# A change to a kernel

A Trainium2 kernel in raw Bass. Each change is traced through the code before it is run; then its result is given, and at the end why.

## The inputs

From the reference program:

~~~python
D_MODEL = 1024
BATCH = 1
SEQ = 512
DEPTH = 2
DEC_BATCH = 8
DEC_SEQ = 8
PAST_LEN = 512
PAGE_SIZE = 128
HEAD_DIM = 64
NSA_HEADS = D_MODEL // (2 * HEAD_DIM)
NSA_KV = 2
NSA_QPG = NSA_HEADS // NSA_KV
NSA_WIDTH = NSA_HEADS * HEAD_DIM
NSA_KV_WIDTH = NSA_KV * HEAD_DIM
CMP_LEN = 32
CMP_STRIDE = 16
CMP_HIDDEN = 2 * HEAD_DIM
SEL_LEN = 64
N_SELECT = 16
WINDOW = 512
NSA_CHUNK = 64
FORCE_SCORE = 1e9
RWKV_HEADS = D_MODEL // (2 * HEAD_DIM)
RWKV_WIDTH = RWKV_HEADS * HEAD_DIM
DECAY_LORA = 64
AAA_LORA = 64
GATE_LORA = 128
RWKV_PROJ = 3 * RWKV_WIDTH + DECAY_LORA + AAA_LORA + GATE_LORA
NSA_PROJ = NSA_WIDTH + 6 * NSA_KV_WIDTH + 3 * NSA_HEADS
EVEN_PROJ = NSA_PROJ + RWKV_PROJ
MIX_WIDTH = NSA_WIDTH + RWKV_WIDTH
CONV_WIDTH = D_MODEL
CONV_K = 3
D_FF = ((8 * D_MODEL // 3 + 255) // 256) * 256
FFN_CONV_K = 3
NUM_BUCKETS = 32
MAX_DISTANCE = 128
N_EVEN = (DEPTH + 1) // 2
N_ODD = DEPTH // 2
RMS_EPS = 1e-6
GN_EPS = 64e-5
~~~

The reference program's inputs, by name, type and shape:

~~~text
x_prompt: float32 [1, 512, 1024]
x_sample: float32 [8, 8, 1024]
cache_cmp_kv: float32 [40, 1, 128, 2, 2, 64]
cache_slc_kv: float32 [40, 1, 128, 2, 2, 64]
cache_win_kv: float32 [8, 1, 512, 2, 2, 64]
state_rwkv_wkv: float32 [8, 1, 8, 64, 64]
state_rwkv_shift: float32 [8, 1, 1792]
state_conv: float32 [8, 1, 2, 1024]
state_ffn_conv: float32 [8, 2, 2, 2816]
page_table: int32 [8, 4]
norm_mix: float32 [2, 1024]
norm_ffn: float32 [2, 1024]
rel_bias: float32 [32, 8]
w_in_even: float32 [1, 1024, 3096]
w_out_even: float32 [1, 1024, 1024]
q_norm: float32 [1, 64]
k_norm: float32 [1, 3, 64]
phi_pe: float32 [1, 2, 32, 64]
phi_w1: float32 [1, 2, 32, 64, 128]
phi_w2: float32 [1, 2, 128, 64]
rwkv_mu: float32 [1, 1792]
rwkv_w0: float32 [1, 512]
rwkv_w2: float32 [1, 64, 512]
rwkv_a0: float32 [1, 512]
rwkv_a2: float32 [1, 64, 512]
rwkv_g2: float32 [1, 128, 512]
rwkv_kk: float32 [1, 512]
rwkv_ka: float32 [1, 512]
rwkv_rk: float32 [1, 8, 64]
rwkv_ln_w: float32 [1, 512]
rwkv_ln_b: float32 [1, 512]
w_in_odd: float32 [1, 1024, 3072]
conv_w: float32 [1, 3, 1024]
w_out_odd: float32 [1, 1024, 1024]
ffn_up: float32 [2, 1024, 5632]
ffn_conv: float32 [2, 3, 2816]
ffn_down: float32 [2, 2816, 1024]
~~~

## The kernel

This version passes the check below. Parts that the changes do not touch are left out, as marked.

~~~python
import concourse.bass as bass
from concourse import mybir
import numpy as np
import math
from contextlib import ExitStack
F32 = mybir.dt.float32
F32R = mybir.dt.float32r
I32 = mybir.dt.int32
ALU = mybir.AluOpType
ACT = mybir.ActivationFunctionType
AX = mybir.AxisListType
D = 1024
KT = D // 128
TP = 512
NB, TS = 8, 8
NS = NB * TS
T = TP + NS
# ... lines 18 to 21 left out
HD = 64
NH = 8
# ... lines 24 to 26 left out
SLAB = 2048
# ... lines 28 to 30 left out
FLOOR = -1e25
# ... lines 32 to 34 left out
RVL = 1168
RV0 = 638
BTW = 1040
# ... lines 38 to 87 left out
def build(nc, a, o, k):
# ... lines 89 to 91 left out
    def at(name, shape, dt, offset):
        names[0] += 1
        return nc.alloc_sbuf_tensor_at(f"{name}_{names[0]}", shape, dt, offset=offset)
# ... lines 95 to 111 left out
    with ctx:
# ... lines 113 to 126 left out
        R = base[0]
        END = nc.sbuf_usable_end
        class Region:
            def __init__(self, start):
                self.at = start + (-start) % 32
            def take(self, name, shape, dt=F32):
                size = 4 * int(np.prod(shape[1:]))
                t = at(name, shape, dt, self.at)
                self.at += size + (-size) % 32
                assert self.at <= END, (name, self.at - END)
                return t
        ps = ctx.enter_context(nc.psum_tensor("ps", [128, 8, 512], F32))
        rv_dram = nc.dram_tensor("rv", (NH, RVL), F32, kind="Internal").ap()
        gate_dram = nc.dram_tensor("gates", (NS, 24), F32, kind="Internal").ap()
# ... lines 141 to 147 left out
        def stage(n, kts, width, src):
            st = dict(base=n_slabs[0], n=n, kts=kts, width=width, src=src, before=tuple(bank_uses))
# ... lines 150 to 175 left out
        def slab_source(st, p, q, m):
            if st is st_odd:
                return cols(w_in_odd, 0, KT, (D, 2 * D, 0)[q % 3] + 256 * (p * (m // 3) + q // 3), 256)
            if st["n"] in (12, 10) and st is not st_odd:
                return st["src"](p * (m // 2) + q // 2, side=q % 2)
            return st["src"](p * m + q)
# ... lines 182 to 202 left out
        def split_lo(pool, st, p, q, m):
# ... lines 204 to 206 left out
            pool.tensor_tensor(slab_view(wlo[slot], st), slab_view(raw[slot], st),
                               slab_view(whi[slot], st).bitcast(F32), ALU.subtract).then_inc(w_lo_ready, 1)
# ... lines 209 to 220 left out
        def products(pe, st, p, q, m, bank, xs, xhi, xlo, ready=None, between=None):
# ... lines 222 to 226 left out
            for j in range(W // 128):
                if between is not None and j == 1:
                    between(pe)
                for t in range(st["kts"]):
# ... lines 231 to 233 left out
                    for n, (w, x) in enumerate(((whi, xhi), (whi, xlo), (wlo, xhi))):
                        for half in range(2):
                            last = pe.matmul(ps[:, bank + 2 * j + half, 0:HT], w[slot][:, c:c + 128],
                                             x[:, xs + t, half * HT:(half + 1) * HT],
                                             start=(t == 0 and n == 0), stop=(t == st["kts"] - 1 and n == 2))
            last.then_inc(slab_done, 1)
        dve_chain, act_chain, pool_chain = Chain(sem("dve_chain")), Chain(sem("act_chain")), Chain(sem("pool_chain"))
# ... lines 241 to 256 left out
        dr = Region(R)
# ... lines 258 to 268 left out
        mr = Region(G0)
# ... lines 270 to 275 left out
        def residual(st, hhi, hlo, gain=None, first=None):
# ... lines 277 to 320 left out
            def vector(dve):
                if first and "dve" in first:
                    first["dve"](dve)
                for g in range(n):
# ... lines 325 to 337 left out
                    for f in range(J * g, J * g + J):
                        dve.wait_ge(u_hi, s0 + f + 1)
                        dve.scalar_tensor_tensor(hlo_d[:, f, :], xT[:, f, :], vec[:, gain + f:gain + f + 1],
                                                 hhi_d[:, f, :].bitcast(F32), ALU.mult, ALU.subtract).then_inc(u_lo, 1)
# ... lines 342 to 350 left out
        def rms_statistic(squared):
# ... lines 352 to 355 left out
            def sums(pe):
                pe.wait_ge(sq_added, 8 * n + 8)
                for half in range(2):
                    last = pe.matmul(ps[:, 6 + half, 0:HT], ones[:, :], sq_sum[:, half * HT:(half + 1) * HT], start=True, stop=True)
# ... lines 360 to 365 left out
            def dve_part(dve):
# ... lines 367 to 370 left out
                dve_chain(dve, dve.reciprocal(rstd_d[:, 0:TP], std_d[:, 0:TP]))
                dve_chain(dve, dve.reciprocal(in_y(rstd_d), std_d[:, TP:T].rearrange("p (b t) -> p b t", b=NB)))
                if squared:
                    dve_chain(dve, dve.tensor_tensor(rstd2_d[:, 0:YW], rstd_d[:, 0:YW], rstd_d[:, 0:YW], ALU.mult))
# ... lines 375 to 383 left out
        def convolve(dve, y, ext, w):
            dve_chain(dve, dve.tensor_scalar(y[:, 0:YW], ext[:, 0:YW], w(0), None, ALU.mult))
            dve_chain(dve, dve.scalar_tensor_tensor(y[:, 0:YW], ext[:, 1:1 + YW], w(1), y[:, 0:YW], ALU.mult, ALU.add))
# ... lines 387 to 390 left out
        def ffn_up(l, st, f0, rms, pads=False):
# ... lines 392 to 403 left out
            def gpsimd(pool):
                for i in range(pairs):
# ... lines 406 to 410 left out
                    for j in range(2):
                        pool.wait_ge(g_hi_ready, t0 + 2 * i + j + 1)
                        pool.tensor_tensor(glo[:, 2 * i + j, :], gf[j][:, :], ghi[:, 2 * i + j, :].bitcast(F32), ALU.subtract).then_inc(g_lo_ready, 1)
# ... lines 414 to 429 left out
            def vector(dve):
                if pads:
# ... lines 432 to 435 left out
                    dve_chain(dve, dve.memset(rstd[:, :], 1.0))
# ... lines 437 to 468 left out
        def conv_in(rms):
# ... lines 470 to 485 left out
            def gpsimd(pool):
                for i, h in HALVES:
# ... lines 488 to 498 left out
                    for j in range(2):
                        tt = tile(i, h, j)
                        pool.wait_ge(g_hi_ready, t0 + tt + 1)
                        pool.tensor_tensor(mlo[:, tt, :], gf[j][:, :], mhi[:, tt, :].bitcast(F32), ALU.subtract).then_inc(g_lo_ready, 1)
# ... lines 503 to 562 left out
        def dense(recurrence, mix):
# ... lines 564 to 578 left out
            with nc.Block() as block:
                @block.sync
                def _(sp):
                    for part in parts:
                        part["sync"](sp)
                @block.scalar
                def _(act):
                    for part in parts:
                        part["act"](act)
                @block.gpsimd
                def _(pool):
                    for part in parts:
                        part["pool"](pool)
                @block.tensor
                def _(pe):
                    for part in parts:
                        part["pe"](pe)
                @block.vector
                def _(dve):
                    for part in parts:
                        part["dve"](dve)
        def store_all():
            reg = Region(R)
# ... lines 602 to 605 left out
            with nc.Block() as block:
                @block.tensor
                def _(pe):
                    for n, (src, r, _) in enumerate(new_states):
                        if n >= 4:
                            pe.wait_ge(st_ev, n - 3)
                        pe.transpose(ps[0:r, n % 4, 0:128], src, ident[:, :]).then_inc(st_t, 1)
# ... lines 613 to 622 left out
                def _(act):
                    for n, (src, r, _) in enumerate(new_states):
# ... lines 625 to 649 left out
                    sp.wait_ge(y_out, 80)
                    sp.wait_ge(st_out_sem, stores[0])
        def even_mixer():
            reg = Region(R)
            hhi, hlo = reg.take("h_hi", [128, KT, TPAD], F32R), reg.take("h_lo", [128, KT, TPAD], F32R)
            MIX = reg.at
            mixf = reg.take("mixf", [128, KT, T])
            ZQ = reg.at
            zq = reg.take("zq", [128, 5, W_NSA])
            E0 = reg.at
            def products_tok(pe, st, p, q, m, before=None):
                g = st["base"] + p * m + q
                slot = (st["base"] + q) % 2
                wait_banks(pe, st, p, q, m)
                pe.wait_ge(w_lo_ready, g + 1)
                W = st["width"]
                for tok in range(5):
                    out = ps[:, 4 * (q % 2) + tok // 2, 256 * (tok % 2):256 * (tok % 2) + W]
                    if before is not None:
                        before(tok)
                    for t in range(KT):
                        for n, (w, x) in enumerate(((whi, hhi), (whi, hlo), (wlo, hhi))):
                            last = pe.matmul(out, x[:, t, 128 * tok:128 * tok + 128], w[slot][:, t * W:t * W + W],
                                             start=(t == 0 and n == 0), stop=(t == KT - 1 and n == 2))
                last.then_inc(slab_done, 1)
            def take_tok(dve, st, p, q, m, c0):
                g = st["base"] + p * m + q
                W, b = min(st["width"], W_NSA - c0), 4 * (q % 2)
                dve.wait_ge(slab_done, g + 1)
                dve.tensor_copy(zq[:, 0:4, bass.ds(c0, W)].rearrange("p (b u) c -> p b u c", u=2),
                                ps[:, b:b + 2, :].rearrange("p b (u c) -> p b u c", u=2)[:, :, :, 0:W])
                dve.tensor_copy(zq[:, 4, bass.ds(c0, W)], ps[:, b + 2, 0:W]).then_inc(banks_free[q % 2], 1)
            w_slots = nc.sbuf_base + (-nc.sbuf_base) % 64
            RAW0, WHI0, WHI1, WLO0, WLO1 = (w_slots + 4 * SLAB * n for n in (0, 2, 3, 4, 5))
            assert st_rw["base"] == 6
            r = Region(E0)
            kcT = r.take("kcT", [128, 288])
            vc = r.take("vc", [128, 3, 128])
            gs = r.take("gate_s", [128, 4, 3])
            gp = r.take("gate_p", [128, 5, 24])
# ... lines 690 to 698 stand in the diff
            KTc = r.take("segT", [128, 2, 8, 290])
            S = [r.take("seg", [128, 16, 256]), at("seg", [128, 16, 256], F32, RAW0)]
# ... lines 701 to 711 stand in the diff
            kcn = rm.take("kcn", [128, 3, 128])
            pe_rows = rm.take("pe_rows", [16, 2, 128])
            gains = rm.take("gains", [128, 3, HD])
            w2 = rm.take("phi_w2", [128, 2, HD])
            gain_c = rm.take("gain_c", [128, HD])
            peT = rm.take("peT", [128, 2, 16])
            relb = rm.take("rel_bias", [NBK, NH])
            pe_bias = rm.take("pe_bias", [128, 2])
            kcs = rm.take("kcs", [128, 3, 2])
            assert rm.at <= MIX + 4 * 4 * T
            r = Region(TB)
            onehot, masked = r.take("onehot", [NBK, RVL]), r.take("masked", [NH, RVL])
            r = Region(TB)
            qsq = r.take("q_sq", [128, 5, 8, HD])
            rv = r.take("rv_sb", [NH, RVL])
            ksq = r.take("k_sq", [128, 5, 2, HD])
            assert r.at <= TB + 4 * 2 * 8 * 290
            XIN0 = TB + 4 * 2 * 8 * 290
            xin = [at("x_in", [128, D], F32, XIN0 + 4 * D * n) for n in range(4)] + [at("x_in", [128, D], F32, EQ)]
            xs = [at("x_scaled", [128, D], F32, ZQ + 4 * D * n) for n in range(5)]
            xsq = at("x_square", [128, D], F32, ZQ + 4 * D * 5)
            hf = [at("hf", [128, 4, 128], F32, MIX + 4 * 4 * T + 2048 * n) for n in range(4)]
            rm = Region(MIX)
            gain_row, gain0 = rm.take("gain_row", [KT, 128]), rm.take("gain_mix", [128, KT])
            xss, xrs = rm.take("x_sum_sq", [128, 5]), rm.take("x_rstd", [128, 5])
            assert rm.at <= MIX + 2304
            row_at = [EQ + 4 * D + 512 * n for n in range(8)] + [E0 + 512 * n for n in range(4)]
            rows = [at("rows_vec", [V_ROWS, 128], F32, row_at[0]), at("rows_f0", [66, 128], F32, row_at[1]),
                    at("rows_f1", [66, 128], F32, row_at[2]), at("rows_conv", [128, 128], F32, row_at[3])]
            rows_st = [[at(f"rows_st{l}{n}", [88, 128], F32, row_at[4 + 4 * l + n]) for n in range(4)] for l in range(2)]
            jobs = [(rows[0], V_ROWS, vec[:, :]), (rows[1], 66, ffnw[:, 0, :, :]), (rows[2], 66, ffnw[:, 1, :, :]),
                    (rows[3], 128, convst[:, :, :, :])]
            for l in range(2):
                for n in range(4):
                    jobs.append((rows_st[l][n], 88, ffnst[:, l, 2 * n:2 * n + 2, :, :]))
            widths = (128, 128, 128, 128, NS)
            job_place = lambda n: ps[:, (3, 7)[(n // 4) % 2], 128 * (n % 4):128 * (n % 4) + jobs[n][1]]
            x_in = [sem(f"x_in{t}") for t in range(5)]
            ident_in, gain_in, gain_ps, gain_sb, cleared = (sem(x) for x in ("ident_in", "gain_in", "gain_ps", "gain_sb", "cleared"))
            xt_ps, xt_sb, ss_ready, ss_taken, std_ready, rs_ready, xs_ready = (sem(x) for x in (
# ... lines 752 to 758 left out
            hid_done, hid_ready, c_done, peb_ps, peb_ready, kc_ready, kc_t = (sem(x) for x in (
                "hid_done", "hid_ready", "c_done", "peb_ps", "peb_ready", "kc_ready", "kc_t"))
# ... lines 761 to 770 left out
            def load_pages(sp, st):
                for b in range(16):
                    page = sp.value_load(pt[0:1, 16 * st + b:16 * st + b + 1], min_val=0, max_val=n_pool - 1)
                    src = a["cache_cmp_kv"][bass.ds(page, 1), 0].rearrange("o (m j) k g d -> (o m) j (k g d)", j=16)
                    sp.dma_start(S[st][8 * b:8 * b + 8, :, :], src).then_inc(s_in[st], 16)
            def regroup(copy, eng, n, g, done):
                kv, st = n // 3, n % 3
                rws = rows_of[st]
                if st < 2:
                    eng.wait_ge(s_in[st], 256)
                    src = S[st][0:rws, :, 128 * kv + 64 * g:128 * kv + 64 * g + 64]
                else:
                    eng.wait_ge(s2_in[kv], 16)
                    src = S2[kv][:, :, 64 * g:64 * g + 64]
                if n >= 1:
                    eng.wait_ge(seg_t, 4 * n - 2 + 2 * g)
                copy(segr[0:rws, g, :, :], src).then_inc(done, 1)
# ... lines 788 to 808 left out
            def head_sums(dve, gi):
                z, sq, nh, s0 = head_view(gi)
                dve.wait_ge(n_sq, gi + 1)
                dve_chain(dve, dve.tensor_reduce(rs[:, :, s0:s0 + nh], sq[:, :, :, :], AX.X, ALU.add))
                dve.tensor_scalar(rs[:, :, s0:s0 + nh], rs[:, :, s0:s0 + nh], 1.0 / HD, EPS, ALU.mult, ALU.add).then_inc(n_ms, 1)
            def head_scale(dve, gi):
                z, sq, nh, s0 = head_view(gi)
                dve.wait_ge(n_std, gi + 1)
                dve_chain(dve, dve.reciprocal(rs[:, :, s0:s0 + nh], rs[:, :, s0:s0 + nh]))
                if gi == 0:
                    dve_chain(dve, dve.tensor_scalar(rs[:, :, 0:8], rs[:, :, 0:8], HD ** -0.5, None, ALU.mult))
                dve_chain(dve, dve.tensor_tensor(z, z, rs[:, :, s0:s0 + nh].rearrange("p t (h o) -> p t h o", o=1).to_broadcast([128, 5, nh, HD]), ALU.mult))
# ... lines 821 to 828 left out
            with nc.Block() as block:
                @block.sync
                def _(sp):
# ... lines 832 to 837 left out
                    sp.dma_start(pt[:, :], a["page_table"].rearrange("(o b) n -> o (b n)", o=1)).then_inc(pt_in, 16)
# ... lines 839 to 843 left out
                    def row_load(dst, src):
                        sp.dma_start(dst, src).then_inc(small_in, 16)
# ... lines 846 to 868 left out
                    def bcast(dst, src, off, n):
                        sp.dma_start(dst, bass.AP(src.tensor, off, [[0, 128], [1, n]])).then_inc(n_in, 16)
# ... lines 871 to 889 left out
                def _(act):
# ... lines 891 to 918 left out
                    def tables_taken(lo, hi):
                        for n in range(lo, hi):
                            act.wait_ge(small_t, 4 * (n // 4) + 4)
                            act.copy(flat(jobs[n][2]), job_place(n)).then_inc(small_ev, 1)
# ... lines 923 to 932 left out
                def _(pe):
                    pe.wait_ge(ident_in, 16)
                    def halves_of(n, src, done):
                        t, c, w = n // 2, n % 2, widths[n // 2]
                        for q in range(4):
                            last = pe.transpose(ps[:, 4 + n % 4, 128 * q:128 * q + w], src[t][0:w, (4 * c + q) * 128:(4 * c + q + 1) * 128], ident[0:w, 0:w])
# ... lines 939 to 963 left out
                    def table_rows(lo, hi):
                        pe.wait_ge(small_in, 16 * (11 + 2 + 1 + 16))
                        for n in range(lo, hi):
                            if n >= 8:
                                pe.wait_ge(small_ev, 4)
                            pe.transpose(job_place(n), jobs[n][0][:, :], ident[0:jobs[n][1], 0:jobs[n][1]]).then_inc(small_t, 1)
# ... lines 970 to 988 left out
                def _(dve):
# ... lines 990 to 1009 left out
                    def low(n):
                        t, c, w = n // 2, n % 2, widths[n // 2]
                        dve.wait_ge(h_hi_ready, n + 1)
                        dve.tensor_tensor(hlo[:, 4 * c:4 * c + 4, 128 * t:128 * t + w], hf[n % 4][:, :, 0:w],
                                          hhi[:, 4 * c:4 * c + 4, 128 * t:128 * t + w].bitcast(F32), ALU.subtract).then_inc(h_lo_ready, 1)
# ... lines 1015 to 1048 left out
            with nc.Block() as block:
                @block.sync
                def _(sp):
                    sp.wait_ge(raw_out, 16 * 9)
                    for kv in range(2):
                        src = o["cmp_p"][0, 0, :, kv].rearrange("(m j) g d -> m j (g d)", j=16)
                        sp.dma_start(S2[kv][:, :, :], src).then_inc(s2_in[kv], 16)
# ... lines 1056 to 1058 left out
                    for grp in range(4):
                        for s2 in range(2):
                            src = bass.AP(gate_dram.tensor, (2 * grp + s2) * TS * 24, [[3, NH], [24, TS], [1, 3]])
                            sp.dma_start(gs[64 * s2:64 * s2 + 64, grp, :], src).then_inc(gate_in, 16)
                    sp.wait_ge(hid_done, 2)
# ... lines 1064 to 1066 left out
                def _(pe):
# ... lines 1068 to 1090 left out
                    def segments(n):
                        rws = rows_of[n % 3]
                        for u in range(4):
# ... lines 1094 to 1104 left out
                            for jj in range(4):
                                src = segr[0:rws, gg, 2 * (j0 + jj):2 * (j0 + jj) + 2, :].rearrange("p j d -> p (j d)")
                                last = pe.transpose(ps[:, e % 4, 128 * jj:128 * jj + rws], src, ident[0:rws, 0:rws])
                            last.then_inc(seg_t, 1)
                    def hidden(kv):
# ... lines 1110 to 1115 left out
                        for gg in range(2):
# ... lines 1117 to 1119 left out
                            last.then_inc(hid_done, 1)
# ... lines 1121 to 1149 left out
                    for n, c0 in enumerate((768, 1024)):
# ... lines 1151 to 1153 left out
                    for n, c0 in enumerate((768, 1024)):
# ... lines 1155 to 1158 left out
                def _(act):
# ... lines 1160 to 1170 left out
                    def taken(n, u):
                        e, gg, j0, rws = 4 * n + u, u // 2, 4 * (u % 2), rows_of[n % 3]
                        act.wait_ge(seg_t, e + 1)
                        if n == 3:
                            act.wait_ge(hid_done, 2)
                        act.copy(KTc[:, gg, j0:j0 + 4, 128 * (n % 3):128 * (n % 3) + rws],
                                 ps[:, e % 4, :].rearrange("p (j n) -> p j n", j=4)[:, :, 0:rws]).then_inc(ev_a, 1)
                    def hidden(kv):
# ... lines 1179 to 1182 left out
                        for gg in range(2):
                            act.wait_ge(hid_done, 2 * kv + gg + 1)
# ... lines 1185 to 1206 left out
                    for n in range(2):
                        act.wait_ge(q_t, 6 + n)
                        for g in range(2):
                            for half in range(2):
                                last = act.copy(k_mv[n][0][g][64 * half:64 * half + 64, :], ps[64 * g:64 * g + 64, n, :])
                        last.then_inc(q_ev, 1)
                @block.vector
                def _(dve):
# ... lines 1215 to 1220 left out
                    for n in range(4):
                        dve.wait_ge(q_ev, n + 1)
                        for g in range(2):
                            last = dve.tensor_tensor(q_st[g][64:128, n, :], ps[64 * g:64 * g + 64, n, :], q_st[g][0:64, n, :].bitcast(F32), ALU.subtract)
# ... lines 1225 to 1228 left out
                                               ps[64 * g:64 * g + 64, 4, 0:256].rearrange("p (h s t) -> p s h t", h=4, s=NB))
                    last.then_inc(q_lo, 1)
                    dve.memset(KTc[:, 0, :, 288:290], 0.0)
                    dve.memset(KTc[:, 1, 0:7, 288:290], 0.0)
                    head_scale(dve, 2)
                    def taken(n, u):
                        e, gg, j0, rws = 4 * n + u, u // 2, 4 * (u % 2), rows_of[n % 3]
                        dve.wait_ge(seg_t, e + 1)
                        if n == 3:
                            dve.wait_ge(hid_done, 2)
                        dve.tensor_copy(KTc[:, gg, j0:j0 + 4, 128 * (n % 3):128 * (n % 3) + rws],
                                        ps[:, e % 4, :].rearrange("p (j n) -> p j n", j=4)[:, :, 0:rws]).then_inc(ev_d, 1)
                    for n in range(6):
                        taken(n, 0)
                        taken(n, 2)
                        if n < 5:
                            regroup(dve.tensor_copy, dve, n + 1, 1, seg_d)
                        if n == 3:
                            dve.wait_ge(kc_sq, 1)
                            dve.tensor_reduce(kcs[:, 0:2, :], kcn[:, 0:2, :].rearrange("p n (g d) -> p n g d", g=2), AX.X, ALU.add)
                            dve_chain(dve, dve.tensor_reduce(kcs[0:32, 2, :], kcn[0:32, 2, :].rearrange("p (g d) -> p g d", g=2), AX.X, ALU.add))
                            dve.tensor_scalar(kcs[:, 0:2, :], kcs[:, 0:2, :], 1.0 / HD, EPS, ALU.mult, ALU.add)
                            dve.tensor_scalar(kcs[0:32, 2, :], kcs[0:32, 2, :], 1.0 / HD, EPS, ALU.mult, ALU.add).then_inc(kc_ms, 1)
                            dve.wait_ge(kc_sq, 2)
                            dve.reciprocal(kcs[:, 0:2, :], kcs[:, 0:2, :])
                            dve_chain(dve, dve.reciprocal(kcs[0:32, 2, :], kcs[0:32, 2, :]))
                            def scaled(rr, lo, hi):
                                nn = hi - lo
                                out = kcn[0:rr, lo:hi, :].rearrange("p n (g d) -> p (n g) d", g=2)
                                src = ps[0:rr, 6, 128 * lo:128 * hi].rearrange("p (n d) -> p n d", d=HD)
                                fac = kcs[0:rr, lo:hi, :].rearrange("p n (g o) -> p (n g) o", o=1).to_broadcast([rr, 2 * nn, HD])
                                dve_chain(dve, dve.tensor_tensor(out, src, fac, ALU.mult))
                                gn = gain_c[0:rr, :].rearrange("p (o d) -> p o d", o=1).to_broadcast([rr, 2 * nn, HD])
                                return dve.tensor_tensor(out, out, gn, ALU.mult)
                            scaled(128, 0, 2).then_inc(kc_ready, 1)
                            scaled(32, 2, 3).then_inc(kc_ready, 1)
                            dve.wait_ge(kc_ready, 2)
                            dve.nop().then_inc(kc_taken, 1)
                        if n == 4:
# ... lines 1268 to 1279 stand in the diff
                            for half in range(2):
                                rows = slice(64 * half, 64 * half + 64)
                                last = dve.tensor_tensor(k_mv[n][1][g][rows, :], ps[64 * g:64 * g + 64, n, :], k_mv[n][0][g][rows, :].bitcast(F32), ALU.subtract)
                    dve.wait_ge(q_t, 8)
                    for n in range(2):
                        last = dve.tensor_copy(kNew[n][:, :], ps[:, 2, 64 * n:64 * n + 64])
                    dve.wait_ge(c_done, 2)
                    dve.tensor_copy(vc[:, 0:2, :], ps[:, 6, 0:256].rearrange("p (a b) -> p a b", a=2))
                    dve.tensor_copy(vc[0:32, 2, :], ps[0:32, 6, 256:384]).then_inc(vc_done, 1)
            r = Region(E2)
            onat = r.take("onat", [128, 4, 512])
            BT = [r.take("BT", [128, BTW]) for _ in range(2)]
            sS = [r.take("s_slc", [128, TP]) for _ in range(2)]
            sW = [r.take("s_win", [128, TP]) for _ in range(2)]
            sC = [r.take("s_cmp", [128, 32]) for _ in range(2)]
            PTs = r.take("PTs", [128, 4, 128])
            PTw = r.take("PTw", [128, 4, 128])
            PTc = r.take("PTc", [32, 128])
            mx = r.take("mx", [128, 2, 3])
            den = r.take("den", [128, 2, 3])
            bt_in, s_ready, s_taken, p_ready, pt_ready, pt_act, pt_dve, o_ready, o_taken, m_ready = (sem(x) for x in (
                "bt_in", "s_ready", "s_taken", "p_ready", "pt_ready", "pt_act", "pt_dve", "o_ready", "o_taken", "m_ready"))
            KV_early = [[[at("kv_rows", [128, 4, 256], F32, place + 4096 * n) for n in range(2)] for place in (WHI0 + 4 * SLAB * g, WLO0 + 4 * SLAB * g)]
                        for g in range(2)]
            kvp_in = [[sem(f"kvp_in{g}{s2}") for s2 in range(2)] for g in range(4)]
            kvw_in = [[sem(f"kvw_in{g}{s2}") for s2 in range(2)] for g in range(4)]
            def load_group(sp, grp, K):
                for s2 in range(2):
                    b = 2 * grp + s2
                    for pg in range(4):
                        page = sp.value_load(pt[0:1, 4 * b + pg:4 * b + pg + 1], min_val=0, max_val=n_pool - 1)
                        src = a["cache_slc_kv"][bass.ds(page, 1), 0].rearrange("o t k g d -> (o t) (k g d)")
                        sp.dma_start(K[0][s2][:, pg, :], src).then_inc(kvp_in[grp][s2], 16)
                    sp.dma_start(K[1][s2][:, :, :], a["cache_win_kv"][b, 0].rearrange("(t p) k g d -> p t (k g d)", p=128)).then_inc(kvw_in[grp][s2], 16)
            on_t, on_ev, ptc_act = sem("on_t"), sem("on_ev"), sem("ptc_act")
            U = 4 * NH
            with nc.Block() as block:
                @block.sync
                def _(sp):
                    for h in range(NH):
                        if h >= 2:
                            sp.wait_ge(s_taken, 4 * (h - 1))
                        src = bass.AP(rv_dram.tensor, h * RVL, [[1, 128], [1, BTW]])
                        sp.dma_start(BT[h % 2][:, :], src).then_inc(bt_in, 16)
                        sp.wait_ge(bt_in, 16 * (h + 1))
                        if h == 3:
                            load_group(sp, 0, KV_early[0])
                        if h == 1:
                            kv_out(sp, 768, o["slc_p"][0, 0], o["slc_s"][:, 0].rearrange("b t k g d -> b t (k g d)"), slc_out)
                            kv_out(sp, 1024, o["win_p"][0, 0], o["win_s"][:, 0, 504:512].rearrange("b t k g d -> b t (k g d)"), slc_out)
                            for b in range(NB):
                                sp.dma_start(o["win_s"][b, 0, 0:504].rearrange("t k g d -> t (k g d)"),
                                             a["cache_win_kv"][b, 0, 8:512].rearrange("t k g d -> t (k g d)")).then_inc(slc_out, 16)
                    sp.wait_ge(slc_out, 16 * 26)
                @block.tensor
                def _(pe):
                    def scores(u):
                        h, qt, s = u // 4, u % 4, u % 2
                        g, hh = h // 4, h % 4
                        if u >= 1:
# ... lines 1340 to 1348 stand in the diff
                            last = pe.matmul(out, q, keys[1], start=False, stop=True)
                        last.then_inc(s_ready, 1)
                    scores(0)
                    scores(1)
                    for u in range(U):
                        h, qt, s = u // 4, u % 4, u % 2
                        g = h // 4
                        pe.wait_ge(p_ready, u + 1)
                        if u >= 1:
                            pe.wait_ge(pt_act, u)
                            pe.wait_ge(pt_dve, u)
                        for kt in range(qt + 1):
                            pe.transpose(ps[:, 5, 128 * kt:128 * kt + 128], sS[s][:, 128 * kt:128 * kt + 128], ident[:, :])
                            pe.transpose(ps[:, 6, 128 * kt:128 * kt + 128], sW[s][:, 128 * kt:128 * kt + 128], ident[:, :])
                        if u + 2 <= U:
                            pe.wait_ge(s_taken, u + 2)
                        pe.transpose(ps[0:32, 4, 256:384], sC[s][:, :], ident[:, :]).then_inc(pt_ready, 1)
                        if u + 2 < U:
                            scores(u + 2)
                        pe.wait_ge(pt_act, u + 1)
                        pe.wait_ge(pt_dve, u + 1)
                        if u >= 1:
                            pe.wait_ge(o_taken, u)
                        O = ps[:, 7, 0:192]
                        pe.matmul(O[:, 0:64], PTc[:, :], vc[0:32, 2, 64 * g:64 * g + 64], start=True, stop=True)
                        for n, (PT, c0) in enumerate(((PTs, 896), (PTw, 1152))):
                            for kt in range(qt + 1):
                                last = pe.matmul(O[:, 64 * (n + 1):64 * (n + 2)], PT[:, kt, :], zq[:, kt, c0 + 64 * g:c0 + 64 * g + 64],
                                                 start=(kt == 0), stop=(kt == qt))
                        last.then_inc(o_ready, 1)
                    for qt in range(4):
                        pe.wait_ge(o_taken, U)
                        for c in range(4):
                            last = pe.matmul(ps[:, qt, 128 * c:128 * c + 128], onat[:, qt, 128 * c:128 * c + 128], flip[:, :], start=True, stop=True)
                        last.then_inc(on_t, 1)
                @block.vector
                def _(dve):
                    def masked_max(u):
                        h, qt, s = u // 4, u % 4, u % 2
                        nk = 128 * (qt + 1)
                        dve.wait_ge(s_ready, u + 1)
                        dve.wait_ge(bt_in, 16 * (h + 1))
                        if u >= 2:
# ... lines 1392 to 1401 stand in the diff
                    masked_max(0)
                    masked_max(1)
                    for u in range(U):
                        h, qt, s = u // 4, u % 4, u % 2
                        dve.wait_ge(pt_ready, u + 1)
                        if u >= 1:
                            dve.wait_ge(o_ready, u)
                        dve.tensor_copy(PTw[:, 0:qt + 1, :], ps[:, 6, 0:128 * (qt + 1)].rearrange("p (a b) -> p a b", b=128)).then_inc(pt_dve, 1)
                        dve.wait_ge(p_ready, u + 1)
                        dve_chain(dve, dve.tensor_scalar(den[:, s, :], den[:, s, :], 1e-30, None, ALU.max))
                        dve_chain(dve, dve.reciprocal(den[:, s, :], den[:, s, :]))
                        dve_chain(dve, dve.tensor_tensor(den[:, s, :], den[:, s, :], gpr[:, qt, 3 * h:3 * h + 3], ALU.mult))
                        if u + 2 < U:
                            masked_max(u + 2)
                        dve.wait_ge(o_ready, u + 1)
                        O, out = ps[:, 7, 0:192], onat[:, qt, 64 * h:64 * h + 64]
                        dve_chain(dve, dve.tensor_scalar(out, O[:, 0:64], den[:, s, 0:1], None, ALU.mult))
                        dve_chain(dve, dve.scalar_tensor_tensor(out, O[:, 64:128], den[:, s, 1:2], out, ALU.mult, ALU.add))
                        dve.scalar_tensor_tensor(out, O[:, 128:192], den[:, s, 2:3], out, ALU.mult, ALU.add).then_inc(o_taken, 1)
                @block.scalar
                def _(act):
                    def exps(u):
                        qt, s = u % 4, u % 2
                        nk = 128 * (qt + 1)
                        act.wait_ge(m_ready, u + 1)
                        if u >= 2:
                            act.wait_ge(o_taken, u - 1)
                        act.activation(sC[s][:, :], sC[s][:, :], ACT.Exp, bias=mx[:, s, 0:1], accum_out=den[:, s, 0:1])
                        act.activation(sS[s][:, 0:nk], sS[s][:, 0:nk], ACT.Exp, bias=mx[:, s, 1:2], accum_out=den[:, s, 1:2])
                        act.activation(sW[s][:, 0:nk], sW[s][:, 0:nk], ACT.Exp, bias=mx[:, s, 2:3], accum_out=den[:, s, 2:3]).then_inc(p_ready, 1)
                    exps(0)
                    for u in range(U):
                        qt = u % 4
                        act.wait_ge(pt_ready, u + 1)
                        if u >= 1:
                            act.wait_ge(o_ready, u)
                        act.copy(PTc[:, :], ps[0:32, 4, 256:384]).then_inc(ptc_act, 1)
                        act.copy(PTs[:, 0:qt + 1, :], ps[:, 5, 0:128 * (qt + 1)].rearrange("p (a b) -> p a b", b=128)).then_inc(pt_act, 1)
                        if u + 1 < U:
                            exps(u + 1)
                    for qt in range(4):
                        act.wait_ge(on_t, qt + 1)
                        act.copy(mixf[:, 0:4, 128 * qt:128 * qt + 128], ps[:, qt, :].rearrange("p (c t) -> p c t", c=4)).then_inc(on_ev, 1)
            r = Region(EQ)
            KV = KV_early + [[[r.take("kv_rows", [128, 4, 256]) for _ in range(2)] for _ in range(2)],
                             [[at("kv_rows", [128, 4, 256], F32, place + 4096 * n) for n in range(2)] for place in (MIX + 4 * 4 * T, RAW0 + 4 * SLAB)]]
# ... lines 1448 to 1471 left out
            with nc.Block() as block:
# ... lines 1473 to 1490 left out
                def _(pe):
                    def keys(n):
# ... lines 1493 to 1501 left out
                    def scores(n):
# ... lines 1503 to 1511 left out
                        if br == 1:
                            last = pe.matmul(ps[rows, 4, 128:256], qbd[:, b, :], kcT[:, 128 * (b // 4):128 * (b // 4) + 128], start=True, stop=True)
                        last.then_inc(kS_done, 1)
                    def group_scores(grp):
                        keys(4 * grp)
                        for n in range(4 * grp, 4 * grp + 4):
                            if n % 4 < 3:
                                keys(n + 1)
# ... lines 1520 to 1554 left out
                def _(act):
                    def keys(grp):
# ... lines 1557 to 1561 left out
                    def outputs_back(grp):
                        act.wait_ge(so_t, grp + 1)
                        for par in range(2):
                            src = ps[0:64, 4, 384:512].rearrange("p (s c r t) -> p s c r t", s=2, c=4, r=2)[:, :, :, par, :]
                            dst = mixf[64 * par:64 * par + 64, 0:4, TP + 16 * grp:TP + 16 * grp + 16].rearrange("p c (s t) -> p s c t", s=2)
                            for s2 in range(2):
                                last = act.copy(dst[:, s2], src[:, s2])
                        last.then_inc(so_ev, 1)
                    keys(0)
                    for grp in range(4):
# ... lines 1572 to 1579 left out
                        if grp < 3:
                            keys(grp + 1)
# ... lines 1582 to 1589 left out
                def _(dve):
# ... lines 1591 to 1598 left out
                    dve_chain(dve, last)
# ... lines 1600 to 1606 left out
                    dve_chain(dve, dve.tensor_tensor(SBw[:, 0:TS], SBs[:, 0:TS], wm[:, :], ALU.add))
                    def take_scores(grp):
# ... lines 1609 to 1611 left out
                        for br in range(2):
                            dve.tensor_tensor_reduce(S2[br][:, 0:TP], ps[:, 2 + br, :], (SBs, SBw)[br][:, :], 1.0, FLOOR, ALU.add, ALU.max, mx2[:, br:br + 1])
                            dve.tensor_tensor_reduce(S2[br][:, TP:TP + NS], ps[:, 4, 64 * br:64 * br + 64], SBn[:, grp, :], 1.0, FLOOR, ALU.add, ALU.max,
                                                     mx2[:, 2 + br:3 + br])
                        dve.tensor_tensor_reduce(Sc[:, :], ps[:, 4, 128:256], SBc[:, grp % 2, :], 1.0, FLOOR, ALU.add, ALU.max, mx2[:, 4:5]).then_inc(ss_taken, 1)
                        dve.wait_ge(ss_taken, grp + 1)
                        dve_chain(dve, dve.tensor_tensor(mx3[:, 0:2], mx2[:, 0:2], mx2[:, 2:4], ALU.max))
# ... lines 1619 to 1621 left out
                    for grp in range(4):
# ... lines 1623 to 1628 left out
                        dve_chain(dve, dve.tensor_scalar(den2[:, :], den2[:, :], 1e-30, None, ALU.max))
                        dve_chain(dve, dve.reciprocal(den2[:, :], den2[:, :]))
                        dve_chain(dve, dve.tensor_tensor(wgt[:, :, :], den2[:, :].rearrange("p (b o) -> p b o", o=1).to_broadcast([128, 3, 2]),
# ... lines 1632 to 1635 left out
                        dve_chain(dve, dve.tensor_tensor(wO[:, :, :], ps[:, 7, 0:384].rearrange("p (n d) -> p n d", d=HD),
# ... lines 1637 to 1640 left out
            RZ = MIX + 4 * KT * T
            r = Region(RZ)
# ... lines 1643 to 1650 left out
            r = Region(R2)
# ... lines 1652 to 1663 left out
            with nc.Block() as block:
# ... lines 1665 to 1719 left out
                def _(dve):
                    for e in ext:
                        dve.memset(e[:, 0:1], 0.0).then_inc(rx_used, 1)
                    def tile(kk, j):
# ... lines 1724 to 1728 left out
                        dve_chain(dve, dve.tensor_tensor(d[:, :], e[:, 0:n], e[:, 1:1 + n], ALU.subtract))
# ... lines 1730 to 1734 left out
                    with dve.Fori(0, 3) as i:
                        dve_chain.begin(i, 4, 3)
# ... lines 1737 to 1739 left out
                        dve_chain.end()
                    for j in range(2):
                        tile(12 + j, j)
            r = Region(R)
# ... lines 1744 to 1748 left out
            assert r.at <= MIX
# ... lines 1750 to 1771 left out
            with nc.Block() as block:
# ... lines 1773 to 1816 left out
                def _(pe):
                    pe.wait_ge(k_in, 112)
                    pe.wait_ge(act_lora, 1)
                    for c in range(4):
# ... lines 1821 to 1823 left out
                        for half in range(2):
                            cols_ = slice(half * HT, (half + 1) * HT)
                            pe.matmul(ps[:, b + half, 0:HT], w2[0:64, 128 * c:128 * c + 128], zz[0:64, 12, cols_], start=True, stop=True)
                            last = pe.matmul(ps[:, b + 2 + half, 0:HT], w2[64:128, 128 * c:128 * c + 128], zz[64:128, 12, cols_], start=True, stop=True)
                        last.then_inc(wa_ps, 1)
                    pe.wait_ge(sig_ready, 4)
                    for c in range(4):
                        pe.wait_ge(sq2_ready, c + 1)
                        for half in range(2):
                            last = pe.matmul(ps[0:NH, half, 0:HT], hsum[:, c, :], squares_[c][:, half * HT:(half + 1) * HT], start=(c == 0), stop=(c == 3))
                    last.then_inc(ss_ps, 1)
                    pe.wait_ge(nrm_ready, 1)
                    for c in range(4):
                        if c == 3:
                            pe.wait_ge(nb_taken, 1)
                        for half in range(2):
                            last = pe.matmul(ps[:, back_bank(c) + half, 0:HT], hback[:, c, :], knorm[:, half * HT:(half + 1) * HT], start=True, stop=True)
                        last.then_inc(nb_ps, 1)
                    pe.wait_ge(nb_taken, 4)
                    for c in range(4):
# ... lines 1844 to 1846 left out
                        for half in range(2):
                            last = pe.matmul(ps[:, bonus_bank(c) + half, 0:HT], hones[:, :], BO[c % 2][:, half * HT:(half + 1) * HT], start=True, stop=True)
# ... lines 1849 to 1857 left out
                def _(dve):
                    L = lambda ins: dve_chain(dve, ins)
# ... lines 1860 to 1865 left out
                    def sums(c):
# ... lines 1867 to 1869 left out
                        dve.tensor_tensor(sg[c][:, :], tt_[c][:, :], sg[c][:, :], ALU.subtract).then_inc(cm_ready, 1)
# ... lines 1871 to 1910 left out
            r = Region(R)
# ... lines 1912 to 1917 left out
            assert r.at <= MIX, r.at - MIX
            S0T = at("s0T", [128, NB, 4, CH], F32, R)
            r = Region(R + 20480)
# ... lines 1921 to 1923 left out
            assert r.at <= MIX
            pdiag = at("p_diag", [128, NB, CH], F32, R + 20480)
            r = Region(WHI0)
# ... lines 1927 to 1930 left out
            r = Region(WLO0)
# ... lines 1932 to 1935 left out
            r = Region(R)
            ysq, yg = ([r.take(x, [128, T]) for _ in range(4)] for x in ("y_sq", "y_gated"))
            warm = r.take("warm", [128, 1])
            r = Region(slots_at + 4 * SLAB)
            gs = [at("gate", [128, T], F32, RZ + 4 * T * 12)] + [r.take("gate", [128, T]) for _ in range(3)]
            assert r.at <= WHI0
            r = Region(RZ)
# ... lines 1943 to 1991 left out
            def main_tensor(pe):
                pe.wait_ge(m_in, 80)
                def gates(c):
                    if c >= 2:
                        pe.wait_ge(gg_sb, c - 1)
                    for half in range(2):
                        last = pe.matmul(ps[:, 2 * (c % 2) + half, 0:HT], g2[:, 128 * c:128 * c + 128], zz[:, 13, half * HT:(half + 1) * HT], start=True, stop=True)
# ... lines 1999 to 2235 left out
                for c in G4:
                    for half in range(2):
                        last = pe.matmul(ps[:, 2 * c + half, 0:HT], cmat[:, :], zz[:, ROW_V + c, half * HT:(half + 1) * HT], start=True, stop=True)
                    last.then_inc(yc_ps, 1)
                pe.wait_ge(yg_ready, 1)
                for c in G4:
                    pe.wait_ge(yc_sb, c + 1)
                    for half in range(2):
                        last = pe.matmul(ps[0:NH, half, 0:HT], hsum[:, c, :], ysq[c][:, half * HT:(half + 1) * HT], start=(c == 0), stop=(c == 3))
# ... lines 2245 to 2252 left out
            def spread(pe, c):
# ... lines 2254 to 2256 left out
                for half in range(2):
                    last = pe.matmul(ps[:, 4 + 2 * (c % 2) + half, 0:HT], hback[:, c, :], gnorm[:, half * HT:(half + 1) * HT], start=True, stop=True)
# ... lines 2259 to 2266 left out
            def main_gpsimd(pool):
# ... lines 2268 to 2294 left out
                for t in range(4):
                    pool.wait_ge(mix_hi_ready, t + 1)
                    pool.tensor_tensor(mlo[:, t, :], mixf[:, t, :], mhi[:, t, :].bitcast(F32), ALU.subtract).then_inc(mix_lo_nsa, 1)
# ... lines 2298 to 2378 left out
            def main_vector(dve):
                L = lambda ins: dve_chain(dve, ins)
# ... lines 2381 to 2385 left out
                def sample():
# ... lines 2387 to 2409 left out
                    for c in G4:
                        b = 2 * (c % 2)
                        S = S0n[:, :, c, :]
# ... lines 2413 to 2489 left out
                def mix_low(c):
                    dve.wait_ge(mix_hi_ready, 5 + c)
                    dve.tensor_tensor(mlo[:, 4 + c, :], mixf[:, 4 + c, :], mhi[:, 4 + c, :].bitcast(F32), ALU.subtract).then_inc(mix_lo_rw, 1)
# ... lines 2493 to 2540 left out
~~~

## The check

Each version is built for the chip and then run in the instruction-level simulator with its race detector on. The run must end, and the outputs must be finite and agree with the reference within bounds. A version can fail by a data race, a semaphore race, a deadlock, NaN or inf, wrong values, a read of memory that it has not written, or a refusal by the build. The simulator fills memory that was never written with NaN and refuses most reads of bytes that still belong to an earlier tile. The race detector takes semaphore waits and drains, with what follows from them, as order. Queue order serves between TensorE's matmuls and transposes, except in the row-tile case below; on another engine it does not order a compute instruction's write after an earlier compute instruction's read, whatever the distance. It also counts as data races, when nothing orders them, two engines on one PSUM bank and 32-partition quadrant, reads included; two matmuls from different row tiles of one tiling mode into one bank and quadrant; and two Pool instructions in which different Q7 cores both read or both write the same 16 partitions, the cores being counted from each operand's start partition. A wait on an engine's compute instruction covers its earlier compute instructions. Most reads of SBUF or PSUM bytes last written under another tensor's name are refused, padding included.

## Change 1, to the kernel above

~~~diff
--- before.py
+++ after.py
@@ -690,9 +690,9 @@
             gpr = r.take("gate_prompt_rev", [128, 4, 24])
             qbd = r.take("qbd", [128, NB, 64])
             kNew = [r.take("k_new", [128, NS]) for _ in range(2)]
+            pt = r.take("pt", [1, 32], I32)
             EQ = r.at
             q_st = [r.take("q_st", [128, 4, TP], F32R), at("q_st", [128, 4, TP], F32R, WHI1)]
-            kc_mv = [[r.take("kc_mv", [128, 32], F32R) for g in range(2)] for part in range(2)]
             E2 = r.at
             rs = r.take("rs", [128, 5, 12])
             TB = r.at
@@ -701,11 +701,12 @@
             S2 = [at("seg_prompt", [32, 16, 128], F32, place) for place in (WHI0, WLO1)]
             segr = at("seg_by_group", [128, 2, 16, HD], F32, WLO0)
             w1 = at("phi_w1", [128, 16, 128], F32, MIX + 4 * 4 * T)
-            k_mv = [[[at("k_mv", [128, TP], F32R, place + 4 * TP * (2 * part + g)) for g in range(2)] for part in range(2)]
-                    for place in (WLO1, MIX + 4 * 4 * T)]
-            rm = Region(MIX + 4 * 4 * T + 8192)
+            kw_mv = [[at("kw_mv", [128, 32 + TP], F32R, MIX + 4 * 4 * T + 4 * (32 + TP) * (2 * part + g)) for g in range(2)] for part in range(2)]
+            kc_mv = [[kw_mv[part][g][:, 0:32] for g in range(2)] for part in range(2)]
+            k_mv = [[[at("k_mv", [128, TP], F32R, WLO1 + 4 * TP * (2 * part + g)) for g in range(2)] for part in range(2)],
+                    [[kw_mv[part][g][:, 32:] for g in range(2)] for part in range(2)]]
+            rm = Region(MIX + 4 * 4 * T + 4 * 4 * (32 + TP))
             flip = rm.take("flip", [128, 128])
-            pt = rm.take("pt", [1, 32], I32)
             assert rm.at <= MIX + 4 * KT * T
             rm = Region(MIX)
             hid = rm.take("hid", [128, 2, 288])
@@ -1268,12 +1269,13 @@
                             dve.wait_ge(kc_t, 1)
                             dve.tensor_copy(kcT[:, :], ps[:, 7, 128:128 + 288]).then_inc(kc_copied, 1)
                             dve.wait_ge(kc_copied, 1)
-                            for g in range(2):
-                                src = kcT[64 * g:64 * g + 64, 256:288]
-                                dve.tensor_copy(kc_mv[0][g][0:64, :], src)
-                                dve_chain(dve, dve.tensor_copy(kc_mv[0][g][64:128, :], src))
-                                for half in range(2):
-                                    dve.tensor_tensor(kc_mv[1][g][64 * half:64 * half + 64, :], src, kc_mv[0][g][64 * g:64 * g + 64, :].bitcast(F32), ALU.subtract)
+                    dve.wait_ge(hid_done, 4)
+                    for g in range(2):
+                        src = kcT[64 * g:64 * g + 64, 256:288]
+                        dve.tensor_copy(kc_mv[0][g][0:64, :], src)
+                        dve_chain(dve, dve.tensor_copy(kc_mv[0][g][64:128, :], src))
+                        for half in range(2):
+                            dve.tensor_tensor(kc_mv[1][g][64 * half:64 * half + 64, :], src, kc_mv[0][g][64 * g:64 * g + 64, :].bitcast(F32), ALU.subtract)
                     for n in range(2):
                         dve.wait_ge(q_ev, 5 + n)
                         for g in range(2):
@@ -1340,9 +1342,13 @@
                             pe.wait_ge(s_taken, u)
                         q = q_st[g][:, hh, 128 * qt:128 * qt + 128]
                         nk = 128 * (qt + 1)
-                        for n, (out, keys) in enumerate(((ps[:, s, 0:nk], [k_mv[0][part][g][:, 0:nk] for part in range(2)]),
-                                                         (ps[:, 2 + s, 0:nk], [k_mv[1][part][g][:, 0:nk] for part in range(2)]),
-                                                         (ps[:, 4, 0:32], [kc_mv[part][g][:, :] for part in range(2)]))):
+                        jobs = [(ps[:, s, 0:nk], [k_mv[0][part][g][:, 0:nk] for part in range(2)])]
+                        if qt < 3:
+                            jobs += [(ps[:, 2 + s, 0:32 + nk], [kw_mv[part][g][:, 0:32 + nk] for part in range(2)])]
+                        else:
+                            jobs += [(ps[:, 2 + s, 0:nk], [k_mv[1][part][g][:, 0:nk] for part in range(2)]),
+                                     (ps[:, 4, 0:32], [kc_mv[part][g] for part in range(2)])]
+                        for n, (out, keys) in enumerate(jobs):
                             if n == 2 and u >= 2:
                                 pe.wait_ge(ptc_act, u - 1)
                             pe.matmul(out, q, keys[0], start=True, stop=False)
@@ -1392,10 +1398,11 @@
                             dve.wait_ge(pt_ready, u - 1)
                         y0 = 511 - 128 * qt
                         B = BT[h % 2]
-                        dve.tensor_tensor_reduce(sC[s][:, :], ps[:, 4, 0:32], B[:, y0 + 31:y0 + 31 + 16 * 31 + 1:16], 1.0, FLOOR,
+                        s_cmp, s_win = (ps[:, 2 + s, 0:32], ps[:, 2 + s, 32:32 + nk]) if qt < 3 else (ps[:, 4, 0:32], ps[:, 2 + s, 0:nk])
+                        dve.tensor_tensor_reduce(sC[s][:, :], s_cmp, B[:, y0 + 31:y0 + 31 + 16 * 31 + 1:16], 1.0, FLOOR,
                                                  ALU.add, ALU.max, mx[:, s, 0:1])
                         dve.tensor_tensor_reduce(sS[s][:, 0:nk], ps[:, s, 0:nk], B[:, y0:y0 + nk], 1.0, FLOOR, ALU.add, ALU.max, mx[:, s, 1:2])
-                        dve.tensor_tensor_reduce(sW[s][:, 0:nk], ps[:, 2 + s, 0:nk], B[:, y0:y0 + nk], 1.0, FLOOR, ALU.add, ALU.max,
+                        dve.tensor_tensor_reduce(sW[s][:, 0:nk], s_win, B[:, y0:y0 + nk], 1.0, FLOOR, ALU.add, ALU.max,
                                                  mx[:, s, 2:3]).then_inc(s_taken, 1)
                         dve.wait_ge(s_taken, u + 1)
                         dve.tensor_scalar(mx[:, s, :], mx[:, s, :], -1.0, None, ALU.mult).then_inc(m_ready, 1)
~~~

### Trace

1. The hunks in order.
 - Hunk 1: `pt` [1, 32] moves to just before `EQ`. The four `kc_mv` tiles leave the space between `q_st` and `E2`.
 - Hunk 2: `kw_mv[part][g]` [128, 544] F32R is placed at MIX + 4\*4\*T. `kc_mv` becomes columns 0:32 of it and `k_mv[1]` columns 32:544. `flip` moves from +8192 to +8704.
 - Hunk 3: the `kc_mv` writes move out of `n == 4` to after the n loop, behind `dve.wait_ge(hid_done, 4)`.
 - Hunk 4: for qt < 3, `scores` issues one matmul pair of 32 + nk columns into bank 2+s. For qt = 3 the old bank 2+s and bank 4 pairs stay.
 - Hunk 5: `masked_max` reads the compressed and window scores from the matching places.

2. Space behind MIX. T = 576, so 4\*4\*T = 9216 bytes and the part up to MIX + 4\*KT\*T is another 9216. One `kw_mv` tile is 4\*544 = 2176 bytes, and four take 8704. `flip` takes 512. The sum is 9216 exactly, so `assert rm.at <= MIX + 4 * KT * T` holds with equality. Each 2176 is 68\*32, so no rounding is added.

3. Bytes around `pt`. From E0: kcT 1152, vc 1536, gs 48 padded to 64, gp 480, gpr 384, qbd 2048, two kNew 512. `pt` therefore starts at E0 + 6176 and ends at EQ, 128 bytes later. Does an early tile cover it? `row_at` uses E0 .. E0 + 2048 and EQ + 4096 .. EQ + 8192; `xin[4]` uses EQ .. EQ + 4096. None touches it.
 `load_group` reads `pt` for group 0 with `KV_early`, and later groups need it too if they use the same function. The later KV region begins with `r = Region(EQ)`, above `pt`, so the table survives.

4. E2 is now EQ + 8192, since only `q_st` stands between. The rows tiles end at EQ + 8192, exactly where `rs` begins, so they do not overlap. E2 and what follows drop by 384 bytes, while Region(EQ) rises by 128. The latter's total is in left-out lines and cannot be formed; the growth is small.

5. Does `kw_mv` overwrite `w1` while it is needed? `w1` spans +0 .. +8192 and the four `kc_mv` pieces start at +0, +2176, +4352 and +6528, all inside it. PE reads `w1` in `hidden(kv)`, which ends each gg with `last.then_inc(hid_done, 1)`: two increments for each kv, four in all. DVE writes only after `dve.wait_ge(hid_done, 4)`, so both trips of kv = 1 are complete. The second load of `w1` is gated by `sp.wait_ge(hid_done, 2)` and feeds those matmuls. The position-bias matmuls stand in left-out lines; the wait covers PE instructions ahead of the fourth increment.
 The old `k_mv[1]` already covered `w1`, and ACT still writes it after `act.wait_ge(q_t, 6 + n)`, behind its own `hidden`, which waits `2 * kv + gg + 1`. ACT writes columns 32:544 and DVE columns 0:32, so the two do not share bytes.

6. Can the new wait hang? When DVE reaches it, `taken(5, 0)` and `taken(5, 2)` are issued and all its regroups are done. What DVE increments afterwards in this block, as printed, is `vc_done` and the chain. `hidden(1)` needs the KTc evacuations and the `w1` load, and neither depends on those later steps. ACT's `q_ev` increments for n = 0 and 1, which DVE awaits next, stand after ACT's `hidden` in its text. No cycle appears in the printed lines.

7. The moved writes themselves. `kcT` is written at n = 4 and `dve.wait_ge(kc_copied, 1)` follows, so the reads of `src` are ordered. The Trainium skill's VectorE page warns that a same-engine read after write needs a semaphore; the `dve_chain` on the second copy covers both copies before the subtraction. The subtraction's two SBUF inputs both start at 64\*g, hence in one quadrant. Outputs are typed F32R, as before. PE reads these in the next Block, after the same boundary as the other `k_mv` writes.

8. Views. `kw_mv[part][g][:, 32:]` is indexed again as `[rows, :]` and bitcast to a type of equal size; `hhi[...].bitcast(F32)` is the same pattern. ACT fills all 512 columns and DVE the 32, so a matmul over 0:32+nk reads only written bytes, under the name `kw_mv`. The list nesting is part outside, g inside, matching `k_mv[1][part][g]`. The local name `jobs` in `scores` hides the outer list only inside that function.

9. Widths in bank 2+s: qt = 0 gives 160 columns, qt = 1 gives 288, qt = 2 gives 416. All are within the 512 fp32 of one bank. qt = 3 would give 544, and it takes the separate branch. Each bank sees one group, `start=True` with keys[0] and then `stop=True` with keys[1].

10. DVE for u = 0 reads `ps[:, 2, 0:32]` and `ps[:, 2, 32:160]`, which are compressed then window, the order of the columns in `kw_mv`. For u = 2 it reads 0:32 and 32:416. For u = 3 it reads bank 4 0:32 and bank 3 0:512. The bias slices are unchanged, and each reduce takes one PSUM input.

11. Does dropping the `ptc_act` wait for qt < 3 expose bank 4? Those trips no longer write or read bank 4 for scores. For u = 3, called in loop trip 1, n reaches 2 and PE waits `ptc_act` ≥ 2, so ACT has finished PTc(1) before PE writes bank 4. DVE reads bank 4 after `s_ready` 4. The next transpose into bank 4, of trip 2, waits `s_taken` ≥ 4, which is that read's completion, and ACT's PTc(2) copy comes after that transpose's `pt_ready`. For u = 31 the wait is `ptc_act` ≥ 30, and trip 30's transpose waits `s_taken` ≥ 32. Thus bank 4 stays ordered among PE, ACT and DVE.
 At a middle trip, u = 8 (qt = 0), transposes into bank 4 first pass `pe.wait_ge(pt_act, u)`, which covers the earlier PTc copy on ACT.

12. Banks s and 2+s: `scores(u)` waits `s_taken` ≥ u, so every read through `masked_max(u-1)` is over. The wider write needs no additional order.

13. `flip` at +8704 sits past `hf`, `w1` and those of the last KV group's tiles that lie in this area, which all end at +8192. Its load is in left-out lines, but no printed neighbour writes those 512 bytes.

14. No fault is found. The riskiest new access is the `kc_mv` write over `w1`, closed by `dve.wait_ge(hid_done, 4)`. Next is bank 4 at qt = 3, closed by the remaining `ptc_act` wait and `s_taken`. What remains uncertain is the unseen Region(EQ) total and the unseen PE lines. The forecast is a pass.

Verdict before the run: it passes the check (chance of passing: 85 in 100).

### Result

The version passed the check. It also gave the right result on a Trainium2 chip.

## Why change 1 passed

A near version failed with a data race:

~~~text
RaceCondition: Single-core race (core 0)
READ(pt_51_99) without proper synchronization with prior op WRITE(kv_rows_139_4485) that updates kvw_in20 to 16, but this READ only waited on kvw_in20 >= 0. The prior op is SDMA packets on HWDGE queue of SP (qSPDynamicHW) engines 0,1,2,3,4,5,6,7,8,9,10,11,12,13,14,15 (#180 on engine 0).
Prior Instruction I-4698 :  SP DMACopy out=[dt.float32@kv_rows_139_4485_set:[[1024, 128], [256, 4], [1, 256]]] in=[dt.float32@in_cache_win_kv_set+524288:[[256, 128], [32768, 4], [1, 256]]] queue=qSPDynamicHW mode=Copy oob_is_err=True cce_op=AluOpType.bypass single_packet=False ant_dge_precooked=True  update:S[kvw_in20]+=16
[cut]
~~~

From that version to this one:

~~~diff
--- before.py
+++ after.py
@@ -691,7 +691,7 @@
             qbd = r.take("qbd", [128, NB, 64])
             kNew = [r.take("k_new", [128, NS]) for _ in range(2)]
+            pt = r.take("pt", [1, 32], I32)
             EQ = r.at
             q_st = [r.take("q_st", [128, 4, TP], F32R), at("q_st", [128, 4, TP], F32R, WHI1)]
-            pt = r.take("pt", [1, 32], I32)
             E2 = r.at
             rs = r.take("rs", [128, 5, 12])
~~~

The easiest place to break was the page table. `pt` leaves the top of the mixf area, where `kw_mv` and `flip` now fill all 9216 bytes. It must stay readable while cache pages load, because `load_group` calls `sp.value_load(pt[...])` between its DMAs. `r = Region(EQ)` later reuses everything from `EQ` upwards.

Taking `pt` before `EQ = r.at` puts its 128 bytes below that region. In the near version `pt` came after the 8192-byte `q_st`, so it began at `EQ + 8192`. The first four `kv_rows` taken from `EQ` are 4096 bytes each, so the third, `K[1][0]` of group 2, also starts at `EQ + 8192`.

The message fits. `kvw_in20` is `kvw_in[2][0]`, and the source offset 524288 equals 4 \* 512 \* 256, row b = 4 of `cache_win_kv`. That write lands on `pt`, and a READ of `pt` follows with no wait for it. The read is likely the page loads of the next `s2`; the message does not print it. The deciding layout comes from the code, and the missing order from the message.

The other new overlap, `kc_mv` over `w1`, is held by `dve.wait_ge(hid_done, 4)`; removing that wait is not run.

The trace in hindsight. Step 3 decided it: `pt` ends at `EQ`, and the later tiles start there. It said later groups need `pt` "if they use the same function"; their calls are left out, and the near version's message shows `pt` read after group 2's window DMA. Step 14 ranked `kc_mv` over `w1` first, while the run that failed was about `pt`.

Step 5 is false in "ACT writes columns 32:544 and DVE columns 0:32": DVE also writes columns 32:544 of the part-1 tiles through `k_mv[n][1][g]`. ACT's printed copies go to part 0 only, so its conclusion stands. Step 8 repeats the slip in "ACT fills all 512 columns and DVE the 32": that holds for the part-0 tiles only, while DVE fills all 544 columns of the part-1 tiles. Every byte is still written, so its conclusion stands too.

The open total of Region(EQ) in steps 4 and 14, the unseen PE lines and the unseen load of `flip` in step 13 rested on left-out lines; the pass settles them for the simulator.

To carry over. When a long-lived table moves in a hand-placed SBUF layout, find every later region that restarts at a nearby base and check in bytes that none of its tiles covers the table while it is still read.
